# A change to a kernel

A Trainium2 kernel in raw Bass. Each change is traced through the code before it is run; then its result is given, and at the end why.

## The inputs

From the reference program:

~~~python
D_MODEL = 1024
BATCH = 1
SEQ = 256
DEPTH = 2
ROPE_THETA = 10000.0
MLA_HEADS = 8
MLA_NOPE_DIM = 64
MLA_ROPE_DIM = 32
MLA_V_DIM = 64
MLA_Q_RANK = 768
MLA_KV_RANK = 256
Q_BLOCK = 128
NSA_HEADS = 8
NSA_GROUPS = 2
NSA_HEADS_PER_GROUP = NSA_HEADS // NSA_GROUPS
NSA_HEAD_DIM = 64
CMP_BLOCK = 32
CMP_STRIDE = 16
CMP_HIDDEN = 2 * NSA_HEAD_DIM
SEL_BLOCK = 64
SEL_TOPN = 16
WINDOW = 512
NSA_Q_CHUNK = 64
FORCE_SCORE = 1e9
PEER_HEADS = 8
PEER_KEY_DIM = 128
PEER_N_KEYS = 128
PEER_N_EXPERTS = PEER_N_KEYS * PEER_N_KEYS
PEER_TOPK = 16
PEER_TOKEN_CHUNK = 128
DEEPNORM_ALPHA = (2 * DEPTH) ** 0.25
DEEPNORM_BETA = (8 * DEPTH) ** -0.25
LN_EPS = 1e-5
RMS_EPS = 1e-6
NEG_BIG = -1e30
MLA_MIX = MLA_HEADS * MLA_V_DIM
NSA_MIX = NSA_HEADS * NSA_HEAD_DIM
IN_WIDTHS = (MLA_Q_RANK, MLA_KV_RANK, MLA_ROPE_DIM, NSA_MIX,
             6 * NSA_GROUPS * NSA_HEAD_DIM, 3 * NSA_HEADS, 2 * D_MODEL)
IN_WIDTH = sum(IN_WIDTHS)
kernel_name = "hybrid_mla_nsa_peer_deepnorm"
~~~

The reference program's inputs, by name, type and shape:

~~~text
x: float32 [1, 256, 1024]
positions: int32 [1, 256]
ln_in_g: float32 [1024]
ln_in_b: float32 [1024]
w_in: float32 [2, 1024, 4408]
mla_q_norm: float32 [2, 768]
mla_w_uq: float32 [2, 768, 768]
mla_kv_norm: float32 [2, 256]
mla_w_ukv: float32 [2, 256, 1024]
nsa_cmp_k_pe: float32 [2, 32, 64]
nsa_cmp_k_w1: float32 [2, 2048, 128]
nsa_cmp_k_w2: float32 [2, 128, 64]
nsa_cmp_v_pe: float32 [2, 32, 64]
nsa_cmp_v_w1: float32 [2, 2048, 128]
nsa_cmp_v_w2: float32 [2, 128, 64]
w_branch_mla: float32 [2, 512, 1024]
w_branch_nsa: float32 [2, 512, 1024]
w_out: float32 [2, 1024, 1024]
ln1_g: float32 [2, 1024]
ln1_b: float32 [2, 1024]
peer_w_query: float32 [2, 1024, 1024]
peer_sub_keys: float32 [2, 8, 2, 128, 64]
peer_u: float32 [2, 16384, 1024]
peer_v: float32 [2, 16384, 1024]
ln2_g: float32 [2, 1024]
ln2_b: float32 [2, 1024]
~~~

## The kernel

This version passes the check below. Parts that the changes do not touch are left out, as marked.

~~~python
from contextlib import ExitStack
import numpy as np
import concourse.bass as bass
from concourse import mybir
F32 = mybir.dt.float32
F32R = mybir.dt.float32r
I32 = mybir.dt.int32
U32 = mybir.dt.uint32
BF16 = mybir.dt.bfloat16
ALU = mybir.AluOpType
ACT = mybir.ActivationFunctionType
AX = mybir.AxisListType
P = 128
SEQ, D, DEPTH = 256, 1024, 2
TT = SEQ // P
DK = D // P
HEADS = 8
NOPE, ROPE, VDIM = 64, 32, 64
QKD = NOPE + ROPE
Q_RANK, KV_RANK = 768, 256
HD = 64
GROUPS = 2
CMP_BLOCK, CMP_STRIDE = 32, 16
NCMP = (SEQ - CMP_BLOCK) // CMP_STRIDE + 1
NKEYS, TOPK = 128, 16
# ... lines 26 to 44 left out
SLOTS = 4
# ... lines 46 to 59 left out
T_U = FRONT
T_V = T_U + NKEYS
NT = T_V + NKEYS
TURNS = NT // SLOTS
AHEAD = 3
assert NT % SLOTS == 0 and FRONT % SLOTS == 0
A_LAT, A_RMS, A_B, A_HID, A_KCVC, A_CS, A_ATT, A_BR, A_PQ, A_SCR, A_U, A_G = (
# ... lines 67 to 72 left out
NACC = 254
R_RMS, R_HID, R_KCVC, R_CS, R_O, R_SCR, R_G = 0, 2, 4, 5, 7, 15, 23
NREADY = R_G + SEQ // 4
NG = SEQ // 4
HOTS = 4
JB, TB = 4, 4
X_XT, X_Q, X_K, X_NQ, X_KT, X_CD, X_HT, X_PC, X_AT, X_XT2, X_PK = 0, 2, 6, 10, 12, 14, 16, 18, 22, 40, 42
NTR = 44
W_UQ, W_UKV, W_A, W_OUT, W_V = range(5)
NWIDE = 5
R_LAT, R_LN1, R_LN2 = TT, TT + 1, 2 * TT + 1
OPEN = 1
UNITS = [("mla", 0), ("mla", 1), ("sel", 0), ("win", 0), ("sel", 1), ("win", 1)]
NU = len(UNITS) * TT
O_OF = [0, 1, 2, 2, 3, 3]
def unit(u):
    tt, i = divmod(u, len(UNITS))
    kind, hg = UNITS[i]
    tr = [X_AT + u] if tt == 0 else [X_AT + 6 + 2 * (u - 6), X_AT + 7 + 2 * (u - 6)]
# ... lines 92 to 99 stand in the diff
    return first + (0, 2, 3, 1)[n - first] if first + SLOTS - 1 in OWN else n
class First(int):
    pass
FIRST = First(0)
class Steps:
    def __init__(self, eng, sem, base, per_pass, apart=None):
        self.eng, self.sem, self.base, self.per_pass, self.n = eng, sem, base, per_pass, 0
# ... lines 107 to 122 left out
def build(nc, t, out):
    with ExitStack() as ctx:
        def sem(name):
            return ctx.enter_context(nc.semaphore(name))
# ... lines 127 to 129 left out
        K = 1024
        big = at("big", [P, NKEYS // JB, SEQ // TB, JB, TB], F32, 0)
# ... lines 132 to 135 left out
        pqT = at("pqT", [P, HEADS, SEQ], F32, 0)
# ... lines 137 to 139 left out
        keys = at("keys", [P, HEADS, NKEYS], F32, 24 * K)
# ... lines 141 to 173 left out
        w_hi = at("w_hi", [P, SLOTS, SEQ], F32R, o + 16 * K)
        w_lo = at("w_lo", [P, SLOTS, SEQ], F32R, o + 20 * K)
# ... lines 176 to 233 left out
        cs = small("cs", [P, TT, HEADS, 16])
# ... lines 235 to 246 left out
        acc = ctx.enter_context(nc.psum_tensor("acc", [P, 2, 512], F32))
        tr = ctx.enter_context(nc.psum_tensor("tr", [P, 2, 512], F32))
        wide = ctx.enter_context(nc.psum_tensor("wide", [P, TT, 1024], F32))
# ... lines 250 to 254 left out
        acc_ready = sem("acc_ready")
        acc_read = [sem("acc_read0"), sem("acc_read1")]
# ... lines 257 to 270 left out
        scores_copied = sem("scores_copied")
# ... lines 272 to 293 left out
        cmp_ready = sem("cmp_ready")
# ... lines 295 to 300 left out
        gate_exp = sem("gate_exp")
        picks_ready = sem("picks_ready")
        distance_done = sem("distance_done")
        hot_i_ready = sem("hot_i_ready")
        differences_ready = sem("differences_ready")
        apart_j_ready = sem("apart_j_ready")
# ... lines 307 to 312 stand in the diff
        ln_step = sem("ln_step")
        pool_step = sem("pool_step")
        warm_step = sem("warm_step")
        stored = sem("stored")
        apart = sem("apart")
        block = ctx.enter_context(nc.Block())
        @block.sync
        def _(sp):
            for free in slot_free:
                sp.sem_inc(free, OPEN)
            sp.dma_start(pos_i[:], t["positions"]).then_inc(pos_loaded, 16)
            sp.dma_start(freq[:], t["freq"].partition_broadcast(P)).then_inc(pos_loaded, 16)
            for tt in range(TT):
                sp.dma_start(xs[:, tt], t["x"][:, tt]).then_inc(x_loaded[tt], 16)
            def load(l, src, first, turns, skip=0):
                with sp.Fori(0, turns) as q:
                    for s in range(SLOTS):
                        turn = l * TURNS + (q + first // SLOTS)
                        sp.wait_ge(slot_free[s], OPEN + turn)
                        sp.dma_start(raw[:, s], src[l, q * SLOTS + (skip + s)]).then_inc(loaded[s], 16)
            def load_tile(l, n, src):
                s = n % SLOTS
                sp.wait_ge(slot_free[s], OPEN + l * TURNS + n // SLOTS)
                sp.dma_start(raw[:, s], src).then_inc(loaded[s], 16)
            def load_past_own(l, first):
                for n in range(first, first + SLOTS):
                    if n == first + SLOTS - 1:
                        sp.wait_ge(slot_free[SLOTS - 1], OPEN + l * TURNS + n // SLOTS)
                        sp.sem_inc(loaded[SLOTS - 1], 16)
                    load_tile(l, n, t["front"][l, n])
            for l in range(DEPTH):
# ... lines 344 to 348 left out
                for c in range(N_BR):
                    n = T_BR + c
                    sp.wait_ge(slot_free[n % SLOTS], OPEN + l * TURNS + n // SLOTS)
                    sp.dma_start(raw[:, n % SLOTS], t["front"][l, T_BR + 2 * (c % 4) + c // 4]).then_inc(loaded[n % SLOTS], 16)
                for n in range(T_OUT, T_OUT + SLOTS):
                    load_tile(l, n, t["front"][l, n])
                sp.dma_start(own_raw[:], t["front"][l, T_PQ - 1]).then_inc(own_loaded, 16)
                for n in range(T_OUT + SLOTS, T_PQ - 1):
                    load_tile(l, n, t["front"][l, n])
                load_past_own(l, T_PQ)
# ... lines 359 to 365 stand in the diff
            last = 2 * TT * (2 * DEPTH)
            sp.wait_ge(x_ready, last + 2)
            sp.dma_start(out[:, 0], xs[:, 0]).then_inc(stored, 16)
            for c in range(2):
                sp.wait_ge(x_ready, last + 2 + c + 1)
                sp.dma_start(out[:, 1, 512 * c:512 * c + 512], xs[:, 1, 512 * c:512 * c + 512]).then_inc(stored, 16)
            sp.wait_ge(stored, 48)
        @block.gpsimd
        def _(pool):
# ... lines 375 to 386 left out
            pat = [[P, TT], [-CMP_STRIDE, NCMP]]
# ... lines 388 to 398 left out
            for l in range(DEPTH):
# ... lines 400 to 412 left out
                pool.dma_start(keys[:], t["sub_keys"][l]).then_inc(keys_loaded, 16)
                pool.wait_ge(acc_ready, l * NREADY + R_SCR)
# ... lines 415 to 419 left out
                def differences(i, e):
                    toks = picksT[:, 0, bass.ds(i * (4 * HOTS) + 4 * e, 4)].unsqueeze(2).broadcast_to([P, 4, P])
                    nc.gpsimd.tensor_tensor(rows_i(i, e), iota[:].unsqueeze(1).broadcast_to([P, 4, P]), toks,
                                            ALU.subtract).then_inc(differences_ready, 1)
# ... lines 424 to 427 left out
                pool.wait_ge(slot_free[(T_V - 1) % SLOTS], OPEN + l * TURNS + (T_V - 1) // SLOTS + 1)
                pool.sem_inc(apart, 1)
                for e in range(2, HOTS):
                    differences(FIRST, e)
                with pool.Fori(1, NG // HOTS) as i:
# ... lines 433 to 439 stand in the diff
                    rsqrt(5 * l + R_LN2 + tt, tt, tt + 1)
        @block.scalar
        def _(act):
            def split_hi(l, q, s):
                act.wait_ge(loaded[s], (l * TURNS + q + 1) * 16)
                nc.scalar.activation(hi[:, s], raw[:, s], ACT.Identity).then_inc(hi_done, 1)
            def split_own_hi(l, nth):
                act.wait_ge(own_loaded, (l * 2 + nth + 1) * 16)
                nc.scalar.activation(own_hi[:], own_raw[:], ACT.Identity).then_inc(hi_done, 1)
            def tile_step(l, n):
                if n + AHEAD != T_PQ - 1:
                    split_hi(l, (n + AHEAD) // SLOTS, (n + AHEAD) % SLOTS)
                if n + AHEAD == T_PQ - SLOTS:
# ... lines 453 to 455 left out
            def tr_copy(l, i, dst, src):
                act.wait_ge(tr_ready, l * NTR + i + 1)
                nc.scalar.activation(dst, src, ACT.Identity).then_inc(tr_read[i % 2], 1)
# ... lines 459 to 462 left out
            nc.scalar.activation(ident_r[:], ident[:], ACT.Identity).then_inc(masks_ready, 1)
            nc.scalar.activation(causal_r[:], causal[:], ACT.Identity).then_inc(masks_ready, 1)
            for l in range(DEPTH):
                warm_up(ACT.Gelu, l * 2 + 1)
                def transposed_hi(first, tt, dst):
                    for cg in range(2):
# ... lines 469 to 474 left out
                        nc.scalar.activation(dst(2 * tt + cg), src.rearrange("p (c t) -> p c t", c=4),
                                             ACT.Identity).then_inc(tr_hi, 1)
# ... lines 477 to 488 left out
                for c in range(N_LAT):
                    tile_used(l, (T_LAT + c) // SLOTS, (T_LAT + c) % SLOTS)
                    nc.scalar.activation(sq[:, c], acc[:, c % 2, :SEQ], ACT.Square).then_inc(sq_done, 1)
# ... lines 492 to 500 left out
                for tt in range(TT):
                    nc.scalar.activation(ngate[:, tt], acc[:, tt, 2 * GW + ROPE:WB], ACT.Sigmoid).then_inc(ngate_ready, 1)
                for n in range(T_UKV, T_MG):
                    tile_step(l, n)
                def gate_copy(c, split=True):
                    n, use = MG_TILE[c], MG_USE[c]
                    tile_used(l, n // SLOTS, n % SLOTS)
                    nc.scalar.activation(gates[:, c], acc[:, use % 2, :SEQ], ACT.Identity).then_inc(acc_read[use % 2], 1)
# ... lines 509 to 520 left out
                for first, dst in ((X_Q, qT), (X_K, kT)):
                    for g in range(4):
                        tt, hg = divmod(g, 2)
# ... lines 524 to 529 left out
                act.wait_ge(acc_ready, l * NREADY + R_HID + 1)
                nc.scalar.activation(hid_n[:nb, 0], acc[:nb, A_HID % 2, :P], ACT.Gelu).then_inc(acc_read[A_HID % 2], 1)
                act.wait_ge(acc_ready, l * NREADY + R_HID + 2)
                nc.scalar.activation(hid_n[:nb, 1], wide[:nb, 1, :P], ACT.Gelu).then_inc(hid_ready, 1)
                tr_copy(l, X_HT, hid[:, 0], tr[:, X_HT % 2, :nb])
                gate_copy(5)
                for tt in range(TT):
                    act.wait_ge(cmp_shifted, l * TT + tt + 1)
                    nc.scalar.activation(cs[:, tt, :, :NCMP], cs[:, tt, :, :NCMP], ACT.Exp).then_inc(cmp_exp, 1)
# ... lines 539 to 544 left out
                def copy_o(oi):
                    act.wait_ge(acc_ready, l * NREADY + R_O + oi + 1)
                    tt, i = divmod(oi, 4)
                    bank = O_USE[oi] % 2
                    nc.scalar.activation(oT_hi[:, i // 2, 2 * (i % 2):2 * (i % 2) + 2, tt * P:(tt + 1) * P],
                                         acc[:, bank, :256].rearrange("p (c t) -> p c t", c=2), ACT.Identity).then_inc(o_hi, 1)
# ... lines 551 to 571 left out
                for u in range(NU + 1):
                    if u == NU - 1:
                        for c in (N_MG - 2, N_MG - 1):
                            act.wait_ge(acc_read[MG_USE[c] % 2], OPEN + l * (NACC // 2) + MG_USE[c] // 2 + 1)
# ... lines 576 to 593 left out
                for q in range(4):
                    tile_step(l, T_BR + 4 + q)
                    act.wait_ge(mix_sum, l * 4 + q + 1)
                    nc.scalar.activation(xT_hi[:, 2 * q:2 * q + 2], mix[:, q % 2, 0].rearrange("p (f t) -> p f t", f=2),
                                         ACT.Identity).then_inc(mix_hi, 1)
# ... lines 599 to 602 left out
                transposed_hi(X_XT2, 1, xT_part)
                warm_up(ACT.Gelu, l * 2 + 2)
                with act.Fori(0, N_PQ // SLOTS) as i:
                    for e in range(SLOTS):
                        tile_used(l, (i + (T_PQ + e) // SLOTS), (T_PQ + e) % SLOTS)
# ... lines 608 to 619 stand in the diff
                    n = T_U + e
                    tile_used(l, (i * 2 + n // SLOTS), n % SLOTS)
                    nc.scalar.activation(big[:, i * 2 + e // JB, :, e % JB], acc[:, e % 2, :SEQ].rearrange("p (g t) -> p g t", t=TB),
                                         ACT.Gelu).then_inc(acc_read[e % 2], 1)
                def after_gelu(i, e):
                    n = T_U + e + AHEAD
# ... lines 626 to 631 left out
                with act.Fori(1, NKEYS // 8 - 1) as i:
# ... lines 633 to 635 left out
                def distances(i, e):
                    act.wait_ge(differences_ready, l * NG + (i * HOTS + (e + 1)))
                    nc.scalar.activation(rows_i(i, e), rows_i(i, e), ACT.Abs).then_inc(distance_done, 1)
                def one_hot(i, e):
                    act.wait_ge(distance_done, l * NG + (i * HOTS + (e + 1)))
                    nc.scalar.activation(rows_i(i, e), rows_i(i, e), ACT.Relu, bias=ones[:, 0:1],
                                         scale=-1.0).then_inc(hot_i_ready, 1)
                for e in range(8):
# ... lines 644 to 647 left out
                    gelu_tile(NKEYS // 8 - 1, e)
# ... lines 649 to 651 left out
                    if e < 7:
                        after_gelu(NKEYS // 8 - 1, e)
                one_hot(FIRST, 1)
                for e in range(2, HOTS):
                    distances(FIRST, e)
                    one_hot(FIRST, e)
                distances(1, 0)
                with act.Fori(1, NG // HOTS - 1) as i:
                    for e in range(HOTS):
                        if e + 1 < HOTS:
                            distances(i, e + 1)
# ... lines 663 to 680 stand in the diff
                    split_w_hi(i, e + AHEAD, n % SLOTS)
                with act.Fori(0, NKEYS // SLOTS - 2) as i:
                    for e in range(SLOTS):
                        split_both_hi(i, e)
                for e in range(SLOTS):
                    split_both_hi(NKEYS // SLOTS - 2, e)
# ... lines 687 to 689 left out
                split_w_hi(0, NKEYS - 1, SLOTS - 1)
        @block.vector
        def _(dve):
            def split_lo(l, q, s):
                dve.wait_ge(hi_done, l * NT + q * SLOTS + s + 1)
                nc.vector.tensor_tensor(lo[:, s], raw[:, s], hi[:, s].bitcast(F32), ALU.subtract).then_inc(lo_done, 1)
            def split_lo_of(l, n):
                s = n % SLOTS
                dve.wait_ge(hi_done, l * NT + nth_split(n) + 1)
                if n in OWN:
                    nc.vector.tensor_tensor(own_lo[:], own_raw[:], own_hi[:].bitcast(F32), ALU.subtract).then_inc(lo_done, 1)
                else:
                    nc.vector.tensor_tensor(lo[:, s], raw[:, s], hi[:, s].bitcast(F32), ALU.subtract).then_inc(lo_done, 1)
            def tile_step(l, n):
                if n + AHEAD != T_PQ - 1:
                    split_lo_of(l, n + AHEAD)
                if n + AHEAD == T_PQ - SLOTS:
# ... lines 707 to 717 left out
            def normalise(tt, nth, loads, chain, meanwhile=None):
# ... lines 719 to 724 left out
                dve.wait_ge(rstd_ready, nth + 1)
# ... lines 726 to 739 left out
            nc.vector.tensor_tensor(next_b[:, G16:], ident[:, G16:], ident[:, :P - G16], ALU.subtract).then_inc(whole_ready, 1)
            nc.vector.tensor_scalar(minus_iota[:], iota[:], -1.0, None, ALU.mult).then_inc(whole_ready, 1)
            nc.vector.tensor_scalar(ones_b[:], iota[:], 0.0, 1.0, ALU.mult, ALU.add).then_inc(whole_ready, 1)
            for l in range(DEPTH):
                st = Steps(dve, dve_step, l * DVE_STEPS, DVE_STEPS)
                def transposed_lo(layer, nth, g):
                    tt, cg = divmod(g, 2)
                    dve.wait_ge(tr_hi, layer * 8 + nth * 4 + g + 1)
                    src = tr[:, cg] if tt == 0 else wide[:, 0, 512 * cg:512 * cg + 512]
                    part = (slice(None), slice(4 * cg, 4 * cg + 4), slice(tt * P, (tt + 1) * P))
                    nc.vector.tensor_tensor(xT_lo[part], src.rearrange("p (c t) -> p c t", c=4), xT_hi[part].bitcast(F32),
                                            ALU.subtract).then_inc(tr_read[cg] if tt == 0 else wide_x_read, 1)
# ... lines 752 to 789 left out
                for c in range(N_LAT):
                    dve.wait_ge(lat_hi, l * N_LAT + c + 1)
                    nc.vector.scalar_tensor_tensor(out=cq_lo[:, c], in0=acc[:, c % 2, :SEQ], scalar=lat_g[:, c:c + 1],
                                                   in1=cq_hi[:, c].bitcast(F32), op0=ALU.mult,
                                                   op1=ALU.subtract).then_inc(acc_read[c % 2], 1)
# ... lines 795 to 809 left out
                dve.wait_ge(acc_ready, l * NREADY + R_RMS + 1)
                nc.vector.tensor_scalar(var[:, 0:TT], acc[:, 0, 0:TT], 1.0 / Q_RANK, RMS_EPS, ALU.mult,
                                        ALU.add).then_inc(acc_read[0], 1)
                dve.wait_ge(acc_ready, l * NREADY + R_RMS + 2)
                st.link(nc.vector.tensor_scalar(var[:, TT:2 * TT], acc[:, 1, 0:TT], 1.0 / KV_RANK, RMS_EPS, ALU.mult, ALU.add))
                nc.vector.tensor_copy(gsum[:, 0:TT], acc[:, 1, 0:TT]).then_inc(acc_read[1], 1)
# ... lines 816 to 830 left out
                for tt in range(TT):
# ... lines 832 to 835 left out
                    nc.vector.tensor_copy(kr[:, tt], acc[:, tt, 2 * GW:2 * GW + ROPE]).then_inc(acc_read[tt], 1)
# ... lines 837 to 845 left out
                for tt in range(TT):
                    dve.wait_ge(wide_read[tt], OPEN + l * NWIDE + W_UQ + 1)
                    part = q_tok[:, tt, :, NOPE:]
                    st.link(rotate(part, part, cos_m[:, tt], sin_m[:, tt], HEADS, ROPE, rope_a, rope_b))
                    tile_step(l, T_A + 2 * tt)
                    dve.wait_ge(acc_read[tt], OPEN + l * (NACC // 2) + (A_B + tt) // 2 + 1)
# ... lines 852 to 859 left out
                for tt in range(TT):
                    def release():
                        nc.vector.tensor_copy(v_win[:, tt], wide[:, tt, ROT * HD:]).then_inc(wide_read[tt], 1)
# ... lines 863 to 876 left out
                for c in range(2):
                    for par in range(2):
                        rows = slice(par * HD, par * HD + HD)
# ... lines 880 to 888 left out
                dve.wait_ge(acc_ready, l * NREADY + R_KCVC + 1)
                b = A_KCVC % 2
                st.link(nc.vector.tensor_copy(kc[:], acc[:, b, 0:GROUPS * NCMP]))
                nc.vector.tensor_copy(vc[:NCMP], acc[:NCMP, b, 64:64 + GROUPS * HD].rearrange(
                    "p (g d) -> p g d", g=GROUPS)).then_inc(acc_read[b], 1)
                tile_step(l, MG_TILE[5])
                m3 = [P, HEADS, NCMP]
                dve.wait_ge(acc_ready, l * NREADY + R_CS + 2)
                for tt in range(TT):
                    for par in range(2):
# ... lines 899 to 901 left out
                        if tt == TT - 1:
                            ins.then_inc(acc_read[par], 1)
                for par in range(2):
                    dve.wait_ge(acc_read[par], OPEN + l * (NACC // 2) + A_CS // 2 + 1)
                for tt in range(TT):
                    e = cs[:, tt, :, :NCMP]
                    st.link(nc.vector.tensor_reduce(cst[:, tt, 0], e, AX.X, ALU.max))
                    nc.vector.tensor_tensor(e, e, cst[:, tt, 0].unsqueeze(2).broadcast_to(m3),
                                            ALU.subtract).then_inc(cmp_shifted, 1)
                tile_step(l, MG_TILE[6])
                for tt in range(TT):
# ... lines 913 to 919 left out
                    nc.vector.tensor_tensor(e, e, cst[:, tt, 2].unsqueeze(2).broadcast_to(m3),
                                            ALU.mult).then_inc(cmp_ready, 1)
# ... lines 922 to 930 left out
                def weights_out(u):
                    kind, hg, tt, oi, trs = unit(u)
# ... lines 933 to 945 left out
                def output_lo(oi):
# ... lines 947 to 949 left out
                    part = (slice(None), i // 2, slice(2 * (i % 2), 2 * (i % 2) + 2), slice(tt * P, (tt + 1) * P))
                    nc.vector.tensor_tensor(oT_lo[part], acc[:, bank, :256].rearrange("p (c t) -> p c t", c=2),
                                            oT_hi[part].bitcast(F32), ALU.subtract).then_inc(acc_read[bank], O_STEPS[oi])
                def branch_out(c, dst):
# ... lines 954 to 957 left out
                    nc.vector.tensor_tensor(dst.rearrange("p (f t) -> p f t", f=2), acc[:, b].rearrange("p (f t) -> p f t", f=2),
                                            gates[:, 8 * e + 2 * q:8 * e + 2 * q + 2], ALU.mult).then_inc(acc_read[b], 1)
# ... lines 960 to 978 left out
                def mixed_lo(q):
                    dve.wait_ge(mix_hi, l * 4 + q + 1)
                    nc.vector.tensor_tensor(xT_lo[:, 2 * q:2 * q + 2], mix[:, q % 2, 0].rearrange("p (f t) -> p f t", f=2),
                                            xT_hi[:, 2 * q:2 * q + 2].bitcast(F32), ALU.subtract).then_inc(mixed_ready, 1)
                for q in range(4):
# ... lines 984 to 986 left out
                    for use in (BR_USE[q], BR_USE[4 + q]):
                        dve.wait_ge(acc_read[use % 2], OPEN + l * (NACC // 2) + use // 2 + 1)
# ... lines 989 to 991 left out
                for n in range(T_OUT, T_PQ - AHEAD):
                    tile_step(l, n)
                def add_and_norm(nth, last_tile, use, request, loads, meanwhile=None):
                    for tt in range(TT):
                        if tt == 0:
                            dve.wait_ge(half_ready, l * 2 + nth + 1)
                        else:
                            tile_used(l, last_tile // SLOTS, last_tile % SLOTS)
                        nc.vector.scalar_tensor_tensor(out=xs[:, tt], in0=xs[:, tt], scalar=ALPHA, in1=wide[:, tt],
# ... lines 1001 to 1006 left out
                tile_step(l, T_PQ - AHEAD)
                transposed_lo(l, 1, 2)
                transposed_lo(l, 1, 3)
                for n in range(T_PQ - AHEAD + 1, T_PQ):
                    tile_step(l, n)
# ... lines 1012 to 1023 stand in the diff
                for b in range(2):
                    dve.wait_ge(acc_read[b], OPEN + l * (NACC // 2) + A_U // 2)
                dve.sem_inc(apart, 1)
                def route(i, turn, splits):
                    rt = Steps(dve, route_step, (l * 16 + i) * ROUTE_STEPS, ROUTE_STEPS, apart)
                    kk = [P, TOPK, TOPK]
                    k2 = [P, 2, TOPK, TOPK]
                    unit_places = picks[:, 0:2].rearrange("p a t (h k) -> p a (t h) k", k=TOPK)[:, :, i]
                    unit_gates = picks[:, 2].rearrange("p t (h k) -> p (t h) k", k=TOPK)[:, i]
                    stages = [
# ... lines 1034 to 1046 left out
                        [lambda: nc.vector.max_index(r_pos[:, 8:16], r_best[:, 8:16], r_c2[:]),
                         lambda: nc.vector.tensor_scalar(unit_gates, r_best[:], r_best[:, 0:1], None, ALU.subtract)],
# ... lines 1049 to 1068 left out
                def after_route(i, e):
                    n = T_U + e + AHEAD
                    split_lo(l, (i * 2 + n // SLOTS), n % SLOTS)
# ... lines 1072 to 1086 left out
                tr_copy(l, X_PK + 1, picksT[:, 2], tr[:, (X_PK + 1) % 2, :SEQ])
                for e in range(5, 7):
                    after_route(NKEYS // 8 - 1, e)
# ... lines 1090 to 1092 left out
                def gated_rows(i, e):
                    dve.wait_ge(apart_j_ready, l * NG + (i * HOTS + (e + 1)))
                    nc.vector.scalar_tensor_tensor(
                        out=rows_j(i, e), in0=wide[:, e % HOTS // 2, 512 * (e % 2):512 * (e % 2) + 512].rearrange("p (t j) -> p t j", t=4),
                        scalar=0.0, in1=picksT[:, 2, bass.ds(i * (4 * HOTS) + 4 * e, 4)].unsqueeze(2).broadcast_to([P, 4, P]),
# ... lines 1098 to 1102 left out
                tile_used(l, (T_V - 1) // SLOTS, (T_V - 1) % SLOTS)
                dve.sem_inc(apart, 1)
                def gate_gelu(i, e):
                    dve.wait_ge(acc_ready, l * NREADY + R_G + 1 + (i * HOTS + e))
                    part = big[:, :, bass.ds(i * HOTS + e, 1)].rearrange("p a g j t -> p (a g) j t")
                    nc.vector.tensor_tensor(part, acc[:, e % 2].rearrange("p (t a j) -> p a j t", t=TB, j=JB), part,
                                            ALU.mult).then_inc(acc_read[e % 2], 1)
                for b in range(2):
                    dve.wait_ge(acc_read[b], OPEN + l * (NACC // 2) + A_G // 2)
                for e in range(HOTS):
                    gated_rows(FIRST, e + 2) if e < 2 else gated_rows(1, e - 2)
                    gate_gelu(0, e)
                with dve.Fori(1, NG // HOTS - 1) as i:
# ... lines 1116 to 1136 stand in the diff
                        split_lo(l, (i + n // SLOTS), n % SLOTS)
                        split_w_lo(i, e + AHEAD, n % SLOTS)
                for e in range(SLOTS):
                    c = NKEYS - 2 * SLOTS + e + AHEAD
                    split_lo_of(l, T_V + c)
                    split_w_lo(0, c, c % SLOTS)
                    if c == NKEYS - SLOTS:
                        split_lo_of(l, NT - 1)
                split_w_lo(0, NKEYS - 1, SLOTS - 1)
                add_and_norm(1, NT - 2, W_V, R_LN2, l * 64 + 96,
# ... lines 1147 to 1149 left out
        def _(pe_):
            mm = nc.tensor.matmul
# ... lines 1152 to 1155 left out
            def tile_ready(l, q, s):
                pe_.wait_ge(lo_done, l * NT + q * SLOTS + s + 1)
            def acc_free(l, use):
                pe_.wait_ge(acc_read[use % 2], OPEN + l * (NACC // 2) + use // 2)
            def tr_free(l, use):
                pe_.wait_ge(tr_read[use % 2], OPEN + l * (NTR // 2) + use // 2)
            def wide_free(l, use):
                for tt in range(TT):
                    pe_.wait_ge(wide_read[tt], OPEN + l * NWIDE + use)
            def columns_tile(s, xh, xl, bank, part=None):
                for k in range(DK):
# ... lines 1167 to 1171 left out
                    if part is not None and k == 3:
                        ins.then_inc(part, 1)
                ins.then_inc(slot_free[s], 1)
            def rows_tile(s, ah, al, first, last, width, offsets, tts=range(TT), hi_lo=None):
                w_hi_part, w_lo_part = hi_lo if hi_lo is not None else (hi[:, s], lo[:, s])
                for tt in tts:
                    tok = slice(tt * P, (tt + 1) * P)
                    for k, (a, w) in enumerate(((al, w_hi_part), (ah, w_lo_part), (ah, w_hi_part))):
                        for h, off in enumerate(offsets):
                            ins = mm(wide[:, tt, 512 * h:512 * h + width], a[:, tok], w[:, off:off + width],
                                     start=first and k == 0, stop=last and k == 2)
                if TT - 1 in tts:
                    ins.then_inc(slot_free[s], 1)
                elif last:
                    ins.then_inc(half_ready, 1)
# ... lines 1187 to 1194 left out
            for l in range(DEPTH):
                def transpose_x(first, nth, use, free):
                    for g in range(4):
                        tt, cg = divmod(g, 2)
                        pe_.wait_ge(x_ready, 4 * nth + g + 1)
# ... lines 1200 to 1213 left out
                def xT_written(first, nth):
                    for b in range(2):
                        pe_.wait_ge(tr_read[b], OPEN + l * (NTR // 2) + first // 2 + 1)
                    pe_.wait_ge(wide_x_read, 2 * nth + 2)
# ... lines 1218 to 1224 left out
                def square_sums():
                    pe_.wait_ge(sq_sum, l * 6 + 6)
                    for b in range(2):
# ... lines 1228 to 1230 left out
                        ins.then_inc(acc_ready, 1)
                def latent_ready(c):
                    pe_.wait_ge(acc_read[c % 2], OPEN + l * (NACC // 2) + (A_LAT + c) // 2 + 1)
# ... lines 1234 to 1275 left out
                def transpose_heads(use, sources, rows):
                    tr_free(l, use)
                    pe_.sem_inc(apart, 1)
                    for j, src in enumerate(sources):
                        ins = nc.tensor.transpose(tr[:rows, use % 2, j * P:(j + 1) * P], src, ident[:])
                    ins.then_inc(tr_ready, 1)
# ... lines 1282 to 1284 left out
                for use, src in ((X_Q, q_tok), (X_K, k_tok)):
                    for g in range(4):
                        tt, hg = divmod(g, 2)
# ... lines 1288 to 1302 left out
                for c, dst in enumerate((acc[:nb, A_HID % 2, :P], wide[:nb, 1, :P])):
                    for r in range(16):
                        ins = mm(dst, blk[:, c, r], w1[:, c, r], start=r == 0, stop=r == 15)
                    ins.then_inc(acc_ready, 1)
                def transpose_hid(c):
                    tr_free(l, X_HT + c)
                    pe_.sem_inc(apart, 1)
                    nc.tensor.transpose(tr[:, (X_HT + c) % 2, :nb], hid_n[:nb, c], ident[:nb, :nb]).then_inc(tr_ready, 1)
                pe_.wait_ge(acc_read[A_HID % 2], OPEN + l * (NACC // 2) + A_HID // 2 + 1)
# ... lines 1312 to 1317 left out
                acc_free(l, A_KCVC)
                b = A_KCVC % 2
                for half in range(2):
                    mm(acc[half * HD:(half + 1) * HD, b, 0:nb], w2[:, 0], hid[:, 0], start=True, stop=True)
                for g in range(GROUPS):
                    ins = mm(acc[:NCMP, b, 64 + g * HD:64 + (g + 1) * HD], hid[:, 1, g * NCMP:(g + 1) * NCMP], w2[:, 1],
                             start=True, stop=True)
                ins.then_inc(acc_ready, 1)
                pe_.wait_ge(acc_read[b], OPEN + l * (NACC // 2) + A_KCVC // 2 + 1)
                for tt in range(TT):
                    acc_free(l, A_CS + tt)
                for i in range(HEADS):
                    tt, pair = divmod(i, 4)
                    for par in range(2):
                        g, half = pair // 2, slice(par * HD, par * HD + HD)
                        ins = mm(acc[:, par, i * 16:i * 16 + NCMP], nqT[half, pair, tt * P:(tt + 1) * P],
                                 kc[half, g * NCMP:(g + 1) * NCMP], start=True, stop=True)
                        if i == HEADS - 1:
# ... lines 1336 to 1345 stand in the diff
                    if u < 2:
                        pe_.wait_ge(wide_read[u], OPEN + l * NWIDE + W_OUT)
                    else:
                        pe_.wait_ge(exp_ready, l * NU + u - 1)
                    tok = slice(tt * P, (tt + 1) * P)
                    banks = wide[:, u % 2].rearrange("p (b h k) -> p b h k", b=2, h=2)
                    def masked(b):
                        return mm(banks[:, b, :, keys_n - P:keys_n], ident_r[:], causal_r[:].unsqueeze(1).broadcast_to([P, 2, P]),
                                  start=False, stop=True, skip_group_check=True)
                    if kind == "mla":
                        for b in range(2):
                            for h in range(2):
                                mm(banks[:, b, h, :keys_n], qT[:QKD, 4 * hg + 2 * b + h, tok], kT[:QKD, 4 * hg + 2 * b + h, :keys_n],
                                   start=h == 0, stop=False, skip_group_check=True)
                            ins = masked(b)
                    else:
                        for h in range(2):
                            for b in range(2):
                                half = slice(b * HD, b * HD + HD)
                                mm(banks[:, b, h, :keys_n], nqT[half, 2 * hg + h, tok],
                                   nkT[half, (0 if kind == "sel" else GROUPS) + hg, :keys_n],
# ... lines 1367 to 1370 left out
                def transpose_p(u):
                    kind, hg, tt, oi, trs = unit(u)
# ... lines 1373 to 1375 left out
                def outputs(u):
                    kind, hg, tt, oi, trs = unit(u)
# ... lines 1378 to 1386 left out
                    if kind == "sel":
                        if hg == 0:
                            for b in range(2):
                                pe_.wait_ge(tr_read[b], OPEN + l * (NTR // 2) + X_PC // 2 + tt + 1)
# ... lines 1391 to 1395 left out
                    for kb in range(tt + 1):
                        last = kind != "sel" and kb == tt
                        pt = pT[:, u % 2, kb].rearrange("p (h t) -> p h t", h=4)
                        if kind == "mla":
                            for h in range(4):
                                ins = mm(out(h), v_mla[:, kb, 4 * hg + h], pt[:, h], start=kb == 0 and h < 2, stop=last,
                                         skip_group_check=True)
                        else:
                            v = (v_sel if kind == "sel" else v_win)[:, kb, hg * HD:(hg + 1) * HD]
                            for dst, p in zip(both, pairs(pt)):
                                ins = mm(dst, v, p, start=False, stop=last, skip_group_check=True)
                    if kind != "sel":
                        ins.then_inc(acc_ready, 1)
                def branch_tile(c):
                    n, bank = T_BR + c, BR_USE[c] % 2
                    s = n % SLOTS
                    acc_free(l, BR_USE[c])
                    tile_ready(l, n // SLOTS, s)
                    for f in range(2):
                        for k in range(4):
                            w = slice(k * 256 + f * P, k * 256 + f * P + P)
                            dst = acc[:, bank, f * SEQ:(f + 1) * SEQ]
                            mm(dst, lo[:, s, w], oT_hi[:, c // 4, k], start=k == 0, stop=False)
                            mm(dst, hi[:, s, w], oT_lo[:, c // 4, k], start=False, stop=False)
                            ins = mm(dst, hi[:, s, w], oT_hi[:, c // 4, k], start=False, stop=k == 3)
                    ins.then_inc(slot_free[s], 1)
                def outputs_read(oi):
                    use = O_USE[oi]
# ... lines 1424 to 1429 stand in the diff
                    if u + 2 < NU:
                        scores(u + 2)
                    if u == NU - 1:
                        outputs_read(4)
                        outputs_read(5)
# ... lines 1435 to 1444 left out
                wide_free(l, W_OUT)
                for k in range(N_OUT - SLOTS):
                    n = T_OUT + k
                    pe_.wait_ge(mixed_ready, OPEN + l * 4 + k // 2 + 1)
                    tile_ready(l, n // SLOTS, n % SLOTS)
                    rows_tile(n % SLOTS, xT_hi[:, k], xT_lo[:, k], k == 0, False, 512, (0, 512))
                for tt in range(TT):
                    for s in LAST_TURN:
# ... lines 1453 to 1456 left out
                        rows_tile(s, xT_hi[:, k], xT_lo[:, k], False, s == LAST_TURN[-1], 512, (0, 512), (tt,), buffers)
                transpose_x(X_XT2, 2 * l + 1, W_OUT + 1, A_PQ + 1)
                xT_written(X_XT2, 2 * l + 1)
                pe_.sem_inc(apart, 1)
                with pe_.Fori(0, N_PQ // SLOTS) as i:
                    for e in range(SLOTS):
                        s, q = (T_PQ + e) % SLOTS, (T_PQ + e) // SLOTS
                        pe_.wait_ge(acc_read[e % 2], OPEN + l * (NACC // 2) + (i * 2 + (A_PQ + e) // 2))
# ... lines 1465 to 1483 stand in the diff
                def u_tile(i, e, part=None):
                    s, q = (T_U + e) % SLOTS, (T_U + e) // SLOTS
                    pe_.wait_ge(acc_read[e % 2], OPEN + l * (NACC // 2) + (i * 4 + (A_U + e) // 2))
                    tile_ready(l, (i * 2 + q), s)
                    columns_tile(s, xT_hi, xT_lo, e % 2, part)
                def apart_j(tt, i, e, fresh):
                    dst = wide[:, e // 2, 512 * (e % 2):512 * (e % 2) + 512].rearrange("p (t j) -> p t j", t=4)
                    ins = mm(dst, places_b[:, tt], next_b[:, bass.ds(i * (4 * HOTS) + 4 * e, 4)].unsqueeze(2).broadcast_to([P, 4, P]),
                             start=fresh, stop=not fresh, skip_group_check=True)
                    if fresh:
                        ins = mm(dst, ones_b[0:1], minus_iota[0:1].unsqueeze(1).broadcast_to([1, 4, P]),
                                 start=False, stop=True, skip_group_check=True)
                    ins.then_inc(apart_j_ready, 1)
                with pe_.Fori(0, NKEYS // 8 - 1) as i:
                    for e in range(8):
                        u_tile(i, e)
                for e in range(8):
                    u_tile(NKEYS // 8 - 1, e, quarter_read if e == 7 else None)
# ... lines 1502 to 1507 left out
                    if e == 6:
                        pe_.wait_ge(whole_ready, 4 + l + 1)
                        wide_free(l, W_V)
                        for q in range(HOTS):
                            apart_j(0, 0, q, True)
                def gates_of(i, e):
                    pe_.wait_ge(acc_read[e % 2], OPEN + l * (NACC // 2) + (i * 2 + (A_G + e) // 2))
                    pe_.wait_ge(hot_i_ready, l * NG + (i * HOTS + (e + 1)))
                    pe_.wait_ge(hot_j_ready, l * NG + (i * HOTS + (e + 1)))
                    for r in range(4):
                        ins = mm(acc[:, e % 2, r * P:(r + 1) * P], rows_i(i, e)[:, r], rows_j(i, e)[:, r], start=True, stop=True)
                    ins.then_inc(acc_ready, 1)
                def step(i, nxt, fresh=False):
                    for e in range(HOTS):
# ... lines 1522 to 1524 left out
                half = NG // HOTS // TT
                step(FIRST, (0, 1))
                with pe_.Fori(1, half - 1) as i:
                    step(i, (0, i + 1))
                step(half - 1, (1, 0), True)
                with pe_.Fori(half, 2 * half - 1) as i:
                    step(i, (1, i - (half - 1)))
                step(2 * half - 1, None)
# ... lines 1533 to 1550 stand in the diff
ROUTE_STEPS = 25
def lay_out(a):
    L = DEPTH
    w_in = a["w_in"]
    def columns(w, first, width=P):
        part = w[:, first:first + width]
        return part.reshape(-1, P, width).transpose(1, 0, 2).reshape(P, -1)
# ... lines 1558 to 1611 left out
~~~

## The check

Each version is built for the chip and then run in the instruction-level simulator with its race detector on. The run must end, and the outputs must be finite and agree with the reference within bounds. A version can fail by a data race, a semaphore race, a deadlock, NaN or inf, wrong values, a read of memory that it has not written, or a refusal by the build. The simulator fills memory that was never written with NaN and refuses most reads of bytes that still belong to an earlier tile.

## Change 1, to the kernel above

~~~diff
--- before.py
+++ after.py
@@ -92,8 +92,12 @@
     return kind, hg, tt, tt * 4 + O_OF[i], tr
 def place_of(u, h):
     return h if unit(u)[0] == "mla" else 2 * (h % 2) + h // 2
-def score_bank(acc, wide, c, p):
-    return acc[:, p] if c % 2 == 0 else wide[:, c // 2, 512 * p:512 * p + 512]
+SCORE_ORDER = (0, 2, 1, 3)
+NWHOLE = NKEYS - 2
+def score_bank(acc, tr, wide, c, p):
+    if c % 2 == 0:
+        return wide[:, c // 2, 512 * p:512 * p + 512]
+    return (acc if c == 1 else tr)[:, p]
 OWN = (T_PQ - 1, NT - 1)
 def nth_split(n):
     first = n // SLOTS * SLOTS
@@ -307,6 +311,8 @@
         whole_ready = sem("whole_ready")
         hot_j_ready = sem("hot_j_ready")
         w_hi_done = sem("w_hi_done")
+        w_half_hi = sem("w_half_hi")
+        w_half_lo = sem("w_half_lo")
         w_lo_done = sem("w_lo_done")
         dve_step = sem("dve_step")
         route_step = sem("route_step")
@@ -359,7 +365,7 @@
                 load(l, t["front"], T_PQ + SLOTS, 1, T_PQ + SLOTS)
                 load(l, t["peer_u"], T_U, NKEYS // SLOTS)
                 load(l, t["peer_v"], T_V, NKEYS // SLOTS - 1)
-                sp.wait_ge(w_lo_done, l * NKEYS + 48)
+                sp.wait_ge(w_lo_done, l * NWHOLE + 48)
                 sp.dma_start(own_raw[:], t["peer_v"][l, NKEYS - 1]).then_inc(own_loaded, 16)
                 for n in range(NT - SLOTS, NT - 1):
                     load_tile(l, n, t["peer_v"][l, n - T_V])
@@ -433,7 +439,7 @@
                     for e in range(HOTS):
                         pool.wait_ge(acc_ready, l * NREADY + (R_G + 1 - HOTS) + (i * HOTS + e))
                         differences(i, e)
-                pool.wait_ge(w_lo_done, l * NKEYS + 48)
+                pool.wait_ge(w_lo_done, l * NWHOLE + 48)
                 for r in range(2):
                     pool.dma_start(ln_par[:, r], t["ln"][l * 2 + 2, r].partition_broadcast(P)).then_inc(ln_loaded, 16)
                 for tt in range(TT):
@@ -608,12 +614,12 @@
                         nc.scalar.activation(pqT[:, i * SLOTS + e], acc[:, e % 2, :SEQ],
                                              ACT.Identity).then_inc(acc_read[e % 2], 1)
                         split_hi(l, (i + (T_PQ + e + AHEAD) // SLOTS), (T_PQ + e + AHEAD) % SLOTS)
-                for c in range(4):
-                    act.wait_ge(acc_ready, l * NREADY + R_SCR + 2 * c + 1)
+                for nth, c in enumerate(SCORE_ORDER):
+                    act.wait_ge(acc_ready, l * NREADY + R_SCR + 2 * nth + 1)
                     ins = nc.scalar.activation(scr[:, 4 * c:4 * c + 4, 0:P],
-                                               score_bank(acc, wide, c, 0).rearrange("p (u n) -> p u n", u=4), ACT.Identity)
-                    if c % 2 == 0:
-                        ins.then_inc(acc_read[0], 1)
+                                               score_bank(acc, tr, wide, c, 0).rearrange("p (u n) -> p u n", u=4), ACT.Identity)
+                    if c == 1:
+                        ins.then_inc(acc_read[0], 2)
                     else:
                         ins.then_inc(scores_copied, 1)
                 def gelu_tile(i, e):
@@ -663,18 +669,28 @@
                         else:
                             distances(i + 1, 0)
                         one_hot(i, e)
+                def split_w_half_hi(j, tt):
+                    g = slice(tt * (NG // TT), (tt + 1) * (NG // TT))
+                    nc.scalar.activation(w_hi[:, j, tt * P:(tt + 1) * P].rearrange("p (g t) -> p g t", t=TB), big[:, 0, g, j],
+                                         ACT.Identity).then_inc(w_half_hi, 1)
                 for e in range(HOTS):
                     if e + 1 < HOTS:
                         distances(NG // HOTS - 1, e + 1)
                     one_hot(NG // HOTS - 1, e)
+                for b in range(2):
+                    act.wait_ge(acc_read[b], OPEN + l * (NACC // 2) + (A_G + NG // TT) // 2)
+                act.wait_ge(acc_ready, l * NREADY + R_G + NG - HOTS + 1)
+                for j in range(2):
+                    split_w_half_hi(j, 0)
                 after_gelu(NKEYS // 8 - 1, 7)
                 def split_w_hi(i, c, s):
                     nc.scalar.activation(w_hi[:, s].rearrange("p (g t) -> p g t", t=TB), big[:, i + c // JB, :, c % JB],
                                          ACT.Identity).then_inc(w_hi_done, 1)
                 for b in range(2):
                     act.wait_ge(acc_read[b], OPEN + l * (NACC // 2) + NACC // 2)
-                for j in range(AHEAD):
-                    split_w_hi(0, j, j)
+                for j in range(2):
+                    split_w_half_hi(j, 1)
+                split_w_hi(0, 2, 2)
                 def split_both_hi(i, e):
                     n = T_V + e + AHEAD
                     split_hi(l, (i + n // SLOTS), n % SLOTS)
@@ -1012,12 +1028,12 @@
                 with dve.Fori(0, N_PQ // SLOTS) as i:
                     for e in range(SLOTS):
                         split_lo(l, (i + (T_PQ + e + AHEAD) // SLOTS), (T_PQ + e + AHEAD) % SLOTS)
-                for c in range(4):
-                    dve.wait_ge(acc_ready, l * NREADY + R_SCR + 2 * c + 2)
+                for nth, c in enumerate(SCORE_ORDER):
+                    dve.wait_ge(acc_ready, l * NREADY + R_SCR + 2 * nth + 2)
                     ins = nc.vector.tensor_copy(scr[:, 4 * c:4 * c + 4, P:],
-                                                score_bank(acc, wide, c, 1).rearrange("p (u n) -> p u n", u=4))
-                    if c % 2 == 0:
-                        ins.then_inc(acc_read[1], 1)
+                                                score_bank(acc, tr, wide, c, 1).rearrange("p (u n) -> p u n", u=4))
+                    if c == 1:
+                        ins.then_inc(acc_read[1], 2)
                     else:
                         ins.then_inc(scores_copied, 1)
                 dve.wait_ge(scores_copied, l * 4 + 4)
@@ -1116,21 +1132,30 @@
                     for e in range(HOTS):
                         gated_rows(i, e + 2)
                         gate_gelu(i, e)
+                def split_w_half_lo(j, tt, nth):
+                    g = slice(tt * (NG // TT), (tt + 1) * (NG // TT))
+                    dve.wait_ge(w_half_hi, l * 4 + nth + 1)
+                    part = w_hi[:, j, tt * P:(tt + 1) * P].bitcast(F32).rearrange("p (g t) -> p g t", t=TB)
+                    nc.vector.tensor_tensor(w_lo[:, j, tt * P:(tt + 1) * P].rearrange("p (g t) -> p g t", t=TB), big[:, 0, g, j],
+                                            part, ALU.subtract).then_inc(w_half_lo, 1)
                 for e in range(HOTS):
                     if e + 2 < HOTS:
                         gated_rows(NG // HOTS - 1, e + 2)
+                    if e == HOTS - 1:
+                        for j in range(2):
+                            split_w_half_lo(j, 0, j)
                     gate_gelu(NG // HOTS - 1, e)
                 def split_w_lo(i, c, s):
-                    dve.wait_ge(w_hi_done, l * NKEYS + (i * SLOTS + (c + 1)))
+                    dve.wait_ge(w_hi_done, l * NWHOLE + (i * SLOTS + (c - 1)))
                     part = w_hi[:, s].bitcast(F32).rearrange("p (g t) -> p g t", t=TB)
                     nc.vector.tensor_tensor(w_lo[:, s].rearrange("p (g t) -> p g t", t=TB), big[:, i + c // JB, :, c % JB], part,
                                             ALU.subtract).then_inc(w_lo_done, 1)
                 for b in range(2):
                     dve.wait_ge(acc_read[b], OPEN + l * (NACC // 2) + NACC // 2)
-                for j in range(AHEAD):
-                    if j == AHEAD - 1:
-                        after_route(NKEYS // 8 - 1, 7)
-                    split_w_lo(0, j, j)
+                for j in range(2):
+                    split_w_half_lo(j, 1, 2 + j)
+                after_route(NKEYS // 8 - 1, 7)
+                split_w_lo(0, 2, 2)
                 with dve.Fori(0, NKEYS // SLOTS - 2) as i:
                     for e in range(SLOTS):
                         n = T_V + e + AHEAD
@@ -1336,10 +1361,6 @@
                             ins.then_inc(acc_ready, 1)
                 gate_tile(6)
                 gate_tile(7)
-                for tt in range(TT):
-                    pe_.wait_ge(cmp_ready, l * TT + tt + 1)
-                    for hg in range(2):
-                        transpose_heads(X_PC + 2 * tt + hg, [cs[:, tt, 4 * hg + j, :NCMP] for j in range(4)], NCMP)
                 def scores(u):
                     kind, hg, tt, oi, trs = unit(u)
                     keys_n = (tt + 1) * P
@@ -1424,6 +1445,10 @@
                     pe_.wait_ge(acc_read[use % 2], OPEN + l * (NACC // 2) + use // 2 + 1)
                 scores(0)
                 scores(1)
+                for tt in range(TT):
+                    pe_.wait_ge(cmp_ready, l * TT + tt + 1)
+                    for hg in range(2):
+                        transpose_heads(X_PC + 2 * tt + hg, [cs[:, tt, 4 * hg + j, :NCMP] for j in range(4)], NCMP)
                 for u in range(NU):
                     if u + 8 < N_MG:
                         gate_tile(u + 8)
@@ -1465,19 +1490,19 @@
                         tile_ready(l, (i + q), s)
                         columns_tile(s, xT_hi, xT_lo, e % 2)
                 pe_.wait_ge(keys_loaded, l * 16 + 16)
-                for b in range(2):
-                    pe_.wait_ge(acc_read[b], OPEN + l * (NACC // 2) + A_SCR // 2)
-                for c in range(4):
-                    if c % 2 == 0:
-                        for p in range(2):
-                            acc_free(l, A_SCR + c + p)
+                wide_free(l, W_V)
+                for c in SCORE_ORDER:
+                    if c == 0:
+                        for b in range(2):
+                            pe_.wait_ge(acc_read[b], OPEN + l * (NACC // 2) + A_PQ // 2 + 2)
                     elif c == 1:
-                        wide_free(l, W_V)
+                        for b in range(2):
+                            pe_.wait_ge(acc_read[b], OPEN + l * (NACC // 2) + A_SCR // 2)
                     for r in range(4):
                         for p in range(2):
                             rows = slice(p * HD, (p + 1) * HD)
                             tt, h = divmod(4 * c + r, HEADS)
-                            ins = mm(score_bank(acc, wide, c, p)[:, r * P:(r + 1) * P], pqT[rows, h, tt * P:(tt + 1) * P], keys[rows, h],
+                            ins = mm(score_bank(acc, tr, wide, c, p)[:, r * P:(r + 1) * P], pqT[rows, h, tt * P:(tt + 1) * P], keys[rows, h],
                                      start=True, stop=True)
                             if r == 3:
                                 ins.then_inc(acc_ready, 1)
@@ -1533,18 +1558,25 @@
                 pe_.sem_inc(apart, 1)
                 def v_tile(i, e, first, last, tts=range(TT)):
                     s, q = (T_V + e) % SLOTS, (T_V + e) // SLOTS
-                    pe_.wait_ge(w_lo_done, l * NKEYS + (i * SLOTS + (e + 1)))
+                    pe_.wait_ge(w_lo_done, l * NWHOLE + (i * SLOTS + (e - 1)))
                     tile_ready(l, (i + q), s)
                     rows_tile(s, w_hi[:, s], w_lo[:, s], first, last, 512, (0, 512), tts)
-                for e in range(SLOTS):
-                    v_tile(0, e, e == 0, False)
+                def v_half(e, tt):
+                    pe_.wait_ge(w_half_lo, l * 4 + 2 * tt + e + 1)
+                    tile_ready(l, T_V // SLOTS, e)
+                    rows_tile(e, w_hi[:, e], w_lo[:, e], e == 0, False, 512, (0, 512), (tt,))
+                for tt in range(TT):
+                    for e in range(2):
+                        v_half(e, tt)
+                for e in range(2, SLOTS):
+                    v_tile(0, e, False, False)
                 with pe_.Fori(1, NKEYS // SLOTS - 1) as i:
                     for e in range(SLOTS):
                         v_tile(i, e, False, False)
                 for tt in range(TT):
                     for s in LAST_TURN:
                         n = NT - SLOTS + s
-                        pe_.wait_ge(w_lo_done, l * NKEYS + (n - T_V) + 1)
+                        pe_.wait_ge(w_lo_done, l * NWHOLE + (n - T_V) - 1)
                         buffers = turn_ready(l, n)
                         rows_tile(s, w_hi[:, s], w_lo[:, s], False, s == LAST_TURN[-1], 512, (0, 512), (tt,), buffers)
 DVE_STEPS = 74
~~~

### Trace

1. The hunks, in order.
- `score_bank`: even c now goes to `wide[:, c // 2]`, c=1 to `acc`, c=3 to `tr`. Adds `SCORE_ORDER = (0, 2, 1, 3)` and `NWHOLE = 126`.
- Adds semaphores `w_half_hi` and `w_half_lo`.
- Sync and gpsimd: `w_lo_done` base goes from `l * NKEYS` to `l * NWHOLE`, with 48 kept.
- Scalar, scores: new order. c=1 adds 2 to `acc_read[0]`; the others add 1 to `scores_copied`.
- Scalar, weights: half splits of `w_hi` for j=0,1.
- Vector, scores: the same with `acc_read[1]`. The closing line `dve.wait_ge(scores_copied, l * 4 + 4)` is context.
- Vector, weights: half splits of `w_lo`; `after_route(..., 7)` moves.
- Tensor: the `X_PC` transposes move after `scores(0)` and `scores(1)`; score matmuls take the new banks and waits; `v_half` is added; counts use `NWHOLE`.

2. Score matmul operands. `divmod(4 * c + r, 8)` gives c=0: tt 0, heads 0-3; c=2: tt 1, heads 0-3; c=1: tt 0, heads 4-7; c=3: tt 1, heads 4-7. Are those heads in `pqT` when read? Head e goes through bank e%2. The wait `A_PQ // 2 + 2` on both banks covers two copies each, so heads 0-3. `A_SCR // 2` before c=1 covers the rest. Closed by these two waits.

3. Score banks. `wide_free(l, W_V)` comes before c=0 and, with `xT_written`'s earlier wait on `wide_x_read`, frees both halves of `wide` for c=0 and c=2. For c=1, `A_SCR // 2` on both banks frees `acc`. For c=3, the last printed users of `tr` are the transposes of `X_XT2` = 40; `xT_written` waits `tr_read[b]` up to 40//2+1 = 21 on the same queue before the PQ loop. So all four destinations are free when written.

4. Counts of `acc_read`. The old copies added 1 for c=0 and 1 for c=2, 2 per bank. Now c=1 alone adds 2 to each bank. The total at `A_U // 2` is unchanged. `acc_ready` still receives eight increments, and `2 * nth + 1` and `2 * nth + 2` follow the issue order. Both close.

5. Counts of `scores_copied`. Before, odd c (1 and 3) incremented it: two by scalar and two by vector, 4 per layer, and `l * 4 + 4` was met only by all of them. Now the `else` branch takes c=0, 2 and 3: three on each engine, 6 per layer. The wait is still `l * 4 + 4`. Layer 0 wants 4 of 6. Layer 1 wants 8 when layer 0 alone gave 6, so 2 of its own six suffice.

6. Can different increments meet that wait? In layer 0, vector issues copies 0, 2, 3, and scalar issues 0, 2, 1, 3. Value 4 is reached by vector {0,2} plus scalar {0,2}, or by vector {0,2,3} plus scalar {0}, or by vector {0} plus scalar {0,2,3}. Nothing links the two engines' copies to each other: the matmuls for c=3 wait on no copy of c=0 or c=2, since their destination is `tr`. So the wait names no fixed set of completed copies, and the c=3 increments can land after it.

7. Does a following wait repair it? The next lines wait `acc_read[b]` for `A_U // 2`, which requires the c=1 copies on both engines. The Trainium skill's PSUM page calls the ScalarE queue strict FIFO, so at most scalar copies 0 and 2 are behind that wait. Scalar c=3 is issued after c=1 and stays uncovered; so does vector's own c=3 copy, which increments `scores_copied`. The VectorE page warns that the engine's drain does not make a same-engine read after a write safe.

8. What is left exposed: `scr[:, 12:16]`, whose halves the two c=3 copies write, read later by `route` (the reading lines are left out). Later `hi_done` waits inside the routing may order scalar's c=3 in practice, since those splits are issued after it. That softens the data hazard, but does not make the wait at 4 name one set. In layer 1 the surplus of two from layer 0 loosens the wait further. The `tr` banks of c=3 are reused at `X_PK` = 42, whose `tr_free` asks only 42//2 = 21, already met, so that reuse rests on waits other than `tr_free`.

9. Half splits, scalar to vector. `w_half_hi` rises in the order (j0,t0), (j1,t0), (j0,t1), (j1,t1). Vector waits `l * 4 + nth + 1` with nth 0, 1, 2, 3. Four per layer, matched. `big` groups 0-31 are final after the 32nd `gate_gelu`; scalar's wait `(A_G + 32) // 2` on both banks covers them. Do `w_hi` and `w_lo` share bytes with the one-hot rows? The added wait `R_G + NG - HOTS + 1` = R_G + 61 suggests a shared region, but the `rows_i` and `rows_j` layout is left out, so this stays undecided.

10. Could the half splits deadlock? Vector asks for `w_half_hi` before its last `gate_gelu`. Scalar's half split needs 61 gate matmul groups, and rows up to 63 were issued earlier by both engines. No cycle appears.

11. Whole splits. c=2 is the first `w_hi_done`, so c - 1 = 1; c=127 gives 126 = `NWHOLE`. Tensor's `i * SLOTS + (e - 1)` gives 1 for c=2 and 3 for c=4. The last turn's `(n - T_V) - 1` gives 126 for tile 127. Closed.

12. `v_half`. With tts=(0,), `last` false and no tt 1, `rows_tile` increments nothing; with (1,) it frees the slot once. `start` is set for e=0 in each tt, whose banks differ. `w_half_lo` waits 1, 2, 3, 4 match vector's order. Tiles T_V and T_V+1 are split before the moved `after_route(..., 7)`, which handles T_V+2. Closed.

13. Moved `X_PC` transposes. `scores(0)` and `scores(1)` wait on `wide_read` for `W_OUT`, and no printed line makes that depend on `X_PC`. The remaining waits are left out. No fault is shown.

14. Weighing. The printed fault is `scores_copied`: six increments per layer against a wait of four, from two engines not ordered with each other. The wait is met by varying increments on every layer, before any routing read, so a semaphore race is forecast.

Verdict before the run: it fails with a semaphore race (chance of passing: 5 in 100).

### Result

The version failed with a semaphore race.

~~~text
SemaphoreRace: DVE (I-2990) waits for semaphore $131 scores_copied >= 4, which can be met by Activation (I-1248) (incremented it to 1), Activation (I-1250) (incremented it to 2), DVE (I-2981) (incremented it to 3), DVE (I-2983) (incremented it to 4) and also by Activation (I-1248) (incremented it to 1), Activation (I-1250) (incremented it to 2), DVE (I-2981) (incremented it to 3), Activation (I-1254) (incremented it to 6): on hardware the wait may pass after either.
~~~

## Trying a fix

Steps 5 and 6 found this. By issue order, Activation I-1248, I-1250 and I-1254 are likely ScalarE's c = 0, 2, 3 copies; DVE I-2981 and I-2983 are VectorE's c = 0, 2. DVE I-2990's wait at 4 must count all six increments per layer.

~~~diff
--- before.py
+++ after.py
@@ -1037,5 +1037,5 @@
                     else:
                         ins.then_inc(scores_copied, 1)
-                dve.wait_ge(scores_copied, l * 4 + 4)
+                dve.wait_ge(scores_copied, l * 6 + 6)
                 for b in range(2):
                     dve.wait_ge(acc_read[b], OPEN + l * (NACC // 2) + A_U // 2)
~~~

Three copies on each engine give 6 in layer 0 and 12 in layer 1, so only the complete set meets each wait, and both c=3 halves are covered before routing. All six copies can run without passing this wait, so it adds no deadlock. What remains is a left-out wait on scores_copied, or a second fault in the half splits, whose row layout is left out; the printed counts there agree. Chance of passing: 88 in 100.

The patched version passed the check.

The pass confirms that a wait for all six increments removes the race, and that no later fault shows in the simulator; the patched version was not run on a chip. It cures the fault: routing now follows every copy counted on `scores_copied`. It gives up no part of the change and adds no order beyond what the wait was there to give. One semaphore per engine, each waited on for 3 per layer, would also do. The half splits were not tested alone.

## Why change 1 failed

The rule, which the message states, is that a wait must not be reachable through different increments. A count below the total names one set where something orders the increments left out after the wait, or after those that it counts. Before the change the `c % 2 == 0` branch left four increments per layer, so `l * 4 + 4` was the full count and needed no order between the engines.

On a chip the wait could pass with a c=3 copy into `scr` pending. Whether a stale read follows is unclear, because the `route` lines that read it are left out.

The trace in hindsight. Steps 5 and 6 decided it. Step 6 misstates vector's list: vector also issues the c=1 copy, which raises `acc_read[1]` and not `scores_copied`, so its sets stand. The message's first set is step 6's vector {0,2} plus scalar {0,2}; its second is vector {0} plus scalar {0,2,3}. Step 8's exposed read of `scr[:, 12:16]` rests on left-out lines and stays open. Its second concern, `tr` reuse at `X_PK`, also rested on left-out lines. The doubts left in steps 9 and 13 rested on left-out lines too; the patched version keeps that code and shows no fault there in the simulator.

To carry over. When a change moves copies between semaphores, recount the increments per layer on each branch and compare them with every wait on that semaphore, including waits that the diff shows only as context.
